# A change to a kernel

A Trainium2 kernel in raw Bass. Each change is traced through the code before it is run; then its result is given, and at the end why.

## The inputs

From the reference program:

~~~python
D_MODEL = 1024
BATCH = 1
SEQ = 1024
DEPTH = 1
D_MIX = D_MODEL
D_CONV = D_MIX // 2
CONV_GROUPS = 8
D_GLA = D_MIX - D_CONV
GLA_HEADS = 4
HEAD_V = D_GLA // GLA_HEADS
HEAD_K = HEAD_V // 2
D_GLA_K = GLA_HEADS * HEAD_K
GATE_RANK = 16
GATE_NORMALIZER = 16.0
CHUNK = 64
D_FF = 2816
CONV_WIDTH = 3
EPS = 1e-6
SPLIT_SIZES = (D_CONV, D_CONV, D_CONV,
               D_GLA_K, D_GLA_K, D_GLA, D_GLA,
               GATE_RANK, GATE_RANK)
D_IN = sum(SPLIT_SIZES)
N_MIXERS = 2
RMS_EPS = 1e-6
MLA_HEADS = 8
QK_NOPE_DIM = 128
QK_ROPE_DIM = 64
V_HEAD_DIM = 128
Q_LORA_RANK = 384
KV_LORA_RANK = 256
ROPE_THETA = 10000.0
Q_BLOCK = 128
MLA_WIDTH = MLA_HEADS * V_HEAD_DIM
MLA_QK_DIM = QK_NOPE_DIM + QK_ROPE_DIM
MLA_IN_WIDTH = Q_LORA_RANK + KV_LORA_RANK + QK_ROPE_DIM + MLA_WIDTH
HYENA_WIDTH = D_MODEL
HYENA_ORDER = 2
SHORT_CONV = 3
POS_EMB_DIM = 33
POS_BANDS = (POS_EMB_DIM - 1) // 2
FILTER_HIDDEN = 64
N_DIRS = 2
DECAY_TARGET = 1e-2
FAST_DECAY_PCT = 0.3
def setup_inputs(seed=0):
    out = dict(first_inputs(seed))
    for name, value in second_inputs(seed + 1).items():
        if name != "x":
            out[name + "_2"] = value
    return out
def setup_inputs(seed=0):
    import zlib
    import numpy as np
    out = dict(_drawn_inputs(seed))
    spreads = {}
    factors = {'gate_bias_fwd': 4.613,
     'gate_bias_bwd': 4.299,
     'l0_norm_2': 8.0,
     'l0_q_norm_2': 8.0,
     'l0_kv_norm_2': 8.0,
     'final_norm_2': 5.9}
    for name, (base, spread) in spreads.items():
        noise = np.random.default_rng([zlib.crc32(name.encode()), seed]).standard_normal(out[name].shape)
        drawn = base * np.exp(spread * noise) if base else spread * noise
        out[name] = jnp.asarray(drawn.astype(out[name].dtype))
    for name, factor in factors.items():
        out[name] = (out[name] * factor).astype(out[name].dtype)
    return out
~~~

## The kernel

This version passes the check below. Parts that the changes do not touch are left out, as marked.

~~~python
from contextlib import ExitStack
import concourse.bass as bass
from concourse import mybir
ACT = mybir.ActivationFunctionType
ALU = mybir.AluOpType
AX = mybir.AxisListType
F32 = mybir.dt.float32
F32R = mybir.dt.float32r
U8 = mybir.dt.uint8
P = 128
T = 1024
HT = 512
D = 1024
KT = D // P
TT = T // P
FF = 2816
FT = FF // P
HEADS = 4
CH = 64
NCH = T // CH
DMA = 16
# ... lines 22 to 25 left out
QT, KVT = QR // P, KVR // P
CT = QT + KVT
SOFT = (P + ROPE) ** -0.5
RING = 3
STG = 2
U_CONV = 13
U_OUT = 25
U_FF = U_OUT + 16
SP = 5
# ... lines 35 to 41 stand in the diff
DEEP = 5
BY_ACT = (1, 2, 3, *range(U_OUT + 2, U_L0 + 4), *range(U_L0 + 5, U_L0 + 14))
# ... lines 44 to 51 left out
SW_TAKEN = [(q + back, part) for q in range(SP, FT + 1) for back, part in ((-1, "C22"), (-1, "C12"), (0, "C11"))
            if SP <= q + back < FT]
# ... lines 54 to 59 stand in the diff
E_OUT = U_OUT
E_L0 = E_OUT + 2 * KT
E_LAST = E_L0 + 14
GLA_AT = {0: "scores0", 2: "scores1", 4: "keys", 6: "values", 10: "sums", 21: "output", 23: "norm"}
C_PRE, C_POST, C_FPRE, C_FPOST, C_L0, C_FIN = (KT * n for n in range(6))
# ... lines 65 to 71 left out
def block_kernel(nc, xT, w_units, cols, w_gate, cos_t, sin_t, ident_t, mask_t, outT):
    ctx = ExitStack()
    with ctx:
        def sem(name):
            return ctx.enter_context(nc.semaphore(name))
        def sb(name, shape, dt=F32):
            return ctx.enter_context(nc.sbuf_tensor(name, shape, dt))
        def over(*tensors):
            with ExitStack() as s:
                return [s.enter_context(nc.sbuf_tensor(*t)) for t in tensors]
        mix = nc.dram_tensor("mix", (12 * P, T), F32, kind="Internal").ap()
        resid1 = nc.dram_tensor("resid1", (KT, P, T), F32, kind="Internal").ap()
        resid2 = nc.dram_tensor("resid2", (KT, P, T), F32, kind="Internal").ap()
        acts = nc.dram_tensor("acts", (FT, P, T), F32, kind="Internal").ap()
# ... lines 86 to 95 left out
        wstage = sb("wstage", [P, STG, 8, P])
        wh = sb("wh", [P, RING, 8, P], F32R)
        wl = sb("wl", [P, RING, 8, P], F32R)
        rstd = sb("rstd", [P, T])
        root = sb("root", [P, T])
        sq = sb("sq", [P, 2, T])
# ... lines 102 to 105 left out
        yo, = over(("yo", [P, KT, T], F32))
        yoh, = over(("yoh", [P, KT, T], F32R))
        _f, sw3 = over(("pad12", [P, 6, T], F32), ("sw3", [P, 8, P], F32R))
# ... lines 109 to 112 left out
        hh, hl = over(("hh", [P, KT, T], F32R), ("hl", [P, KT, T], F32R))
        hhf, hlf = over(("hhf", [P, KT, T], F32), ("hlf", [P, KT, T], F32))
# ... lines 115 to 128 left out
        _w, xr = over(("pad5", [P, 12, T], F32), ("xr", [P, 2, T], F32))
        uu, t3h, t3l, t4l, t1h, t1l, cc = over(
            ("uu", [P, 2, T], F32), ("t3h", [P, 4, HT], F32R), ("t3l", [P, 4, HT], F32R), ("t4l", [P, 4, HT], F32R),
# ... lines 132 to 137 stand in the diff
            ("kph", [P, T], F32R), ("kpl", [P, T], F32R), ("cost", [P, T], F32), ("sint", [P, T], F32),
            ("cl", [P, CT, T], F32R), ("cq", [P, CT, T], F32), ("acc", [P, T], F32))
# ... lines 140 to 143 left out
        psum = ctx.enter_context(nc.psum_tensor("psum", [P, 8, HT], F32))
# ... lines 145 to 148 left out
        def bank(n):
            return psum[:, n, :]
        def slot(n):
            return psum[:, 2 * n:2 * n + 2, :].rearrange("p a b -> p (a b)")
# ... lines 153 to 159 stand in the diff
        def half_slot(n, part):
            return tuple(w[:, n % RING, 4 * part:4 * part + 4] for w in (wh, wl))
        SW_PLACES = {"P1": half_slot(2 * SP - 1, 0), "P2": half_slot(2 * SP - 1, 1),
                     "P6": half_slot(2 * SP, 0), "P5": half_slot(2 * SP, 1),
                     "P7": half_slot(2 * SP + 1, 0), "P4": half_slot(2 * SP + 1, 1), "P3": (sw3[:, 0:4], sw3[:, 4:8])}
        T0, T1 = slice(0, HT), slice(HT, T)
        SW_HIGH = {"B11": hh[:, 0:4, T0], "B21": hh[:, 4:8, T0], "B22": hh[:, 4:8, T1], "T2": hh[:, 0:4, T1],
                   "T1": t1h[:, :, :], "T3": t3h[:, :, :], "T4": yoh[:, 0:4, T0]}
        SW_LOW = {"B11": hl[:, 0:4, T0], "B21": hl[:, 4:8, T0], "B22": hl[:, 4:8, T1], "T2": hl[:, 0:4, T1],
                  "T1": t1l[:, :, :], "T3": t3l[:, :, :], "T4": t4l[:, :, :]}
        SW_FULL = {"B11": yo[:, 0:4, T0], "B21": yo[:, 4:8, T0], "B22": yo[:, 4:8, T1], "T2": yo[:, 0:4, T1],
# ... lines 171 to 181 stand in the diff
            return U_SW + SW_ORDER.index((q, kind)) + 1
        def taken_after(q, part):
            return 2 * SP + SW_TAKEN.index((q, part)) + 1
        def snapped_after(q, n):
            return 3 * (q - SP) + n + 1
        def snap_place(q, n):
            return (root[:, T0], (root[:, T1], rstd[:, T0])[(q - SP) % 2], rstd[:, T1])[n]
# ... lines 189 to 195 stand in the diff
            return w_loaded[loads(u) % STG], DMA * (loads(u) // STG + 1)
        def pair_stage(q, s):
# ... lines 198 to 207 left out
        def place(u):
            if u < U_OUT:
                return in_slot(u % RING)
            if u < U_FF + 5:
                return OUT_PLACES[u - U_OUT]
            if u < U_SW:
# ... lines 214 to 221 stand in the diff
                return None
            if U_OUT + 3 <= u < U_OUT + 7:
                return U_OUT
            if u == U_OUT + 7:
                return U_OUT + 1
            if u in (U_OUT + 8, U_OUT + 9):
                return u - 6
            if u in (U_OUT + 10, U_OUT + 11):
                return U_OUT + 1
            if U_OUT + 12 <= u < U_FF + 5:
                return u - DEEP + 1
            if U_FF + 5 <= u < U_FF + 8:
                return u - 3
            if U_SW <= u < U_DOWN:
                q, kind = SW_UNITS[u - U_SW]
# ... lines 237 to 251 stand in the diff
            if k < CT:
# ... lines 253 to 262 left out
        def last_place(m, part):
            bk = (2 * (m - (KT - 2)), 2 * (m - (KT - 2)) + 1, m - 2)[part]
# ... lines 265 to 280 left out
        w_high, w_split, w_act = sem("w_high"), sem("w_split"), sem("w_act")
        unit_done = sem("unit_done")
        col_in, const_in, tile_in = sem("col_in"), sem("const_in"), [sem(f"tile_in{k}") for k in range(KT)]
# ... lines 284 to 286 left out
        root_ready, rstd_ready, evac = sem("root_ready"), sem("rstd_ready"), sem("evac")
        go_silu, spilled = sem("go_silu"), [sem(f"spilled{j}") for j in range(3)]
# ... lines 289 to 291 left out
        q_in, k_in, v_in, g_in = sem("q_in"), sem("k_in"), sem("v_in"), [sem("g_in0"), sem("g_in1")]
# ... lines 293 to 301 left out
        acc_step, half_sum, half_root, half_rstd = sem("acc_step"), sem("half_sum"), sem("half_root"), sem("half_rstd")
        half_tile, norm_sum = sem("half_tile"), sem("norm_sum")
        xr_in = [[sem(f"xr_in{k}{half}") for half in range(2)] for k in range(2)]
        res_scaled, res_ready, res_out = sem("res_scaled"), sem("res_ready"), sem("res_out")
        sw_sum, sw_hi, sw_lo, sw_snap = sem("sw_sum"), sem("sw_hi"), sem("sw_lo"), sem("sw_snap")
        w_sum, val_taken, halves_done = sem("w_sum"), sem("val_taken"), sem("halves_done")
# ... lines 308 to 313 stand in the diff
        c_norm, c_hi, c_lo = sem("c_norm"), sem("c_hi"), sem("c_lo")
# ... lines 315 to 327 left out
        fsq_ready, facc_step, fin_ready, out_done = sem("fsq_ready"), sem("facc_step"), sem("fin_ready"), sem("out_done")
        block = ctx.enter_context(nc.Block())
# ... lines 330 to 359 left out
        def _(sync):
            def load(u, s, reuse):
                if reuse is not None:
                    sync.wait_ge(w_split, reuse)
                sync.dma_start(wstage[:, s], w_units[dram_unit(u)]).then_inc(w_loaded[s], DMA)
# ... lines 365 to 373 left out
            def load_unit(u):
                load(u, loads(u) % STG, u - STG + 1)
# ... lines 376 to 427 left out
            def move_residual(n, half, k, source, dest):
                t = slice(half * HT, half * HT + HT)
                sync.wait_ge(res_ready, halves_before(n, half) + k + 1)
# ... lines 431 to 446 stand in the diff
                move_residual(1, 1, k, xT, resid1)
                if k == 3:
                    load_unit(U_FF + 6)
            for u in range(U_FF + 7, U_SW):
# ... lines 451 to 462 stand in the diff
            for u in range(U_L0 + 7, NU):
# ... lines 464 to 473 left out
        def _(pool):
# ... lines 475 to 484 left out
            def split_one(u):
                high, low = place(u)
# ... lines 487 to 540 left out
            for h in range(HEADS - 1):
                pool.wait_ge(yb_hi, h + 1)
                pool.tensor_tensor(ybl[:, h, :], cum[:, h, :], ybh[:, h, :].bitcast(F32),
                                   ALU.subtract).then_inc(yb_lo, 1)
            for u in range(U_OUT + 3, U_FF + 4):
# ... lines 546 to 553 stand in the diff
            pool.wait_ge(unit_done, U_DOWN)
            pool.tensor_tensor(kw[:, :, :], stage(U_L0 + 4)[:, :, 0:ROPE],
                               col[:, C_L0:C_L0 + KT].unsqueeze(2).to_broadcast([P, KT, ROPE]), ALU.mult).then_inc(w_split, 1)
# ... lines 557 to 566 left out
        def _(pe):
# ... lines 568 to 616 left out
            def sum_half(half, n, summed):
                t = slice(half * HT, half * HT + HT)
                pe.wait_ge(acc_step, summed * (KT - 1))
                pe.matmul(bank(n), ones[:, :], root[:, t], start=True, stop=True).then_inc(half_sum, 1)
# ... lines 621 to 751 left out
            def next_layer(n, base, places, emptied, after, sum_bank):
                pe.wait_ge(*emptied(sum_bank))
                if n == 2:
                    norm_sum_half(n, 0, sum_bank)
# ... lines 756 to 761 stand in the diff
                        mm = half_products(bank(2 * j), places[j], k, 0, k == 0, k == KT - 1)
# ... lines 763 to 769 left out
                for bk in (1, 3, 5):
                    pe.wait_ge(*emptied(bk))
                pe.wait_ge(root_ready, 2 * n)
# ... lines 773 to 811 left out
            def product(q, kind):
# ... lines 813 to 820 left out
                elif kind == "P3":
                    pe.wait_ge(up_evac, taken_after(q, "C22"))
                else:
                    pe.wait_ge(sw_snap, snapped_after(q, ("P6", "P7", "P4").index(kind)))
                out = bank(second if kind == "P2" else third if kind in ("P5", "P3") else first)
                high, low = SW_PLACES[kind]
                xh, xl = SW_HIGH[SW_RIGHT[kind]], SW_LOW[SW_RIGHT[kind]]
                for k in range(4):
                    if q == SP and k % 2 == 0:
                        pe.wait_ge(sw_lo, made(SW_RIGHT[kind], k // 2))
                    for n, (w, x) in enumerate(((high, xh), (high, xl), (low, xh))):
                        mm = pe.matmul(out, w[:, k, :], x[:, k, :], start=kind in ("P1", "P2", "P5") and k == n == 0,
                                       stop=k == 3 and n == 2, skip_group_check=True)
# ... lines 834 to 876 stand in the diff
                for k in range(KT):
# ... lines 878 to 1075 left out
        def _(act):
# ... lines 1077 to 1086 left out
            def weight_high(u):
                act.wait_ge(*staged(u))
                if place_free(u) is not None:
                    act.wait_ge(unit_done, place_free(u))
                act.activation(place(u)[0], stage(u), ACT.Copy).then_inc(w_act, 1)
            def take_root(out, src, count, eps, signal):
                act.activation(out, src, ACT.Sqrt, bias=epsc[:, eps:eps + 1], scale=1.0 / count).then_inc(signal, 1)
            def half_roots(half, n, count):
                act.wait_ge(half_sum, count)
                take_root(root[:, half * HT:half * HT + HT], bank(n), D, 0, half_root)
# ... lines 1097 to 1200 left out
            def first_residuals(source):
                for half in range(2):
                    t = slice(half * HT, half * HT + HT)
                    for k in range(2):
                        act.dma_start(xr[:, k, t], source[k, :, t]).then_inc(xr_in[k][half], DMA)
# ... lines 1206 to 1216 left out
            def residual_tile(n, half, k, gain):
                act.wait_ge(res_ready, halves_before(n, half) + k + 1)
                high_and_square(yo[:, k, half * HT:half * HT + HT], gain, k, slice(half * HT, half * HT + HT),
                                (KT - 1) * (2 * n - 1 + half))
            def norm_root(n, half, bk):
                act.wait_ge(norm_sum, 2 * n + half)
                take_root(root[:, half * HT:half * HT + HT], bank(bk), D, 0, root_ready)
# ... lines 1224 to 1268 left out
            def ff_centre(p, s, counted):
                tap = C_CF + 6 * p + 3 * s + 1
                if s and p >= 2:
                    act.wait_ge(act_out[p % 2], DMA * (p // 2))
# ... lines 1273 to 1276 left out
            def old_centre(p, s):
                act.wait_ge(up_evac, 2 * p + s + 1)
# ... lines 1279 to 1281 left out
            def ff_silu(p):
                act.wait_ge(tap_sum, p * 4 + (2 if p < SP else 4))
                act.activation(cc[:, 0, :], cc[:, 0, :], ACT.Silu).then_inc(act_silu, 1)
# ... lines 1285 to 1299 stand in the diff
                    act.wait_ge(*f)
                for piece in range(2):
                    k = slice(2 * piece, 2 * piece + 2)
                    act.activation(SW_HIGH[name][:, k, :], SW_FULL[name][:, k, :], ACT.Copy).then_inc(sw_hi, 1)
            def product_high(q, kind):
                u = product_unit(q, kind)
                if kind in sums_of:
                    act.wait_ge(w_sum, 4 * (q - SP) + ("P5", "P6", "P7", "P3").index(kind) + 1)
                else:
                    act.wait_ge(*pair_staged(q, kind == "P4"))
                act.wait_ge(unit_done, place_free(u))
# ... lines 1311 to 1322 left out
            def value_taken(q):
                act.wait_ge(unit_done, product_done(q, "P4"))
                act.wait_ge(tap_sum, (q - 1) * 4 + (4 if q == SP else 2))
                act.activation(uu[:, 0, T0], bank(4 * (q % 2)), ACT.Copy).then_inc(val_taken, 1)
# ... lines 1327 to 1364 left out
            for q in range(SP + 1, FT):
# ... lines 1366 to 1391 left out
                    snap(q, 2)
# ... lines 1393 to 1450 stand in the diff
            for k in range(KT):
# ... lines 1452 to 1454 left out
            for n in range(CT):
# ... lines 1456 to 1458 left out
                act.activation(sq[:, n % 2, :], c_tile(n), ACT.Square).then_inc(csq_ready, 1)
# ... lines 1460 to 1616 left out
        def _(dve):
# ... lines 1618 to 1622 left out
            def half_inverse(half, count):
                dve.wait_ge(half_root, count)
                t = slice(half * HT, half * HT + HT)
                dve.reciprocal(rstd[:, t], root[:, t]).then_inc(half_rstd, 1)
# ... lines 1627 to 1779 left out
            def residual_tile(n, half, k, post, gain):
                t = slice(half * HT, half * HT + HT)
                before = halves_before(n, half)
                low = lambda k: low_of(yo[:, k, t], gain, k, t, KT + before + k + 1)
                if k == 0:
                    dve.wait_ge(half_rstd, 2 * n - 1 + half)
                dve.scalar_tensor_tensor(yo[:, k, t], yo[:, k, t], col[:, post + k:post + k + 1],
                                         rstd[:, t], ALU.mult, ALU.mult).then_inc(res_scaled, 1)
                if k:
                    low(k - 1)
                dve.wait_ge(res_scaled, before + k + 1)
                dve.wait_ge(xr_in[k % 2][half], DMA * (4 * (n - 1) + k // 2 + 1))
                dve.tensor_tensor(yo[:, k, t], yo[:, k, t], xr[:, k % 2, t], ALU.add).then_inc(res_ready, 1)
                def squares(k):
                    dve.wait_ge(sq_ready, KT + before + k + 1)
                    dve.wait_ge(sq_used, (KT - 1) * (2 * n - 1 + half) + k - 1)
                    dve.tensor_tensor(root[:, t], root[:, t], sq[:, k % 2, t], ALU.add).then_inc(sq_used, 1)
                if k > 1:
                    squares(k - 1)
                if k == KT - 1:
                    low(k)
                    squares(k)
# ... lines 1802 to 1872 left out
            def left_sums(q):
# ... lines 1874 to 1876 left out
                dve.tensor_tensor(sums_of["P5"], b[:, 0:4], b[:, 4:8], ALU.add).then_inc(w_sum, 1)
                dve.wait_ge(w_sum, 4 * (q - SP) + 1)
                dve.tensor_tensor(sums_of["P6"], sums_of["P5"], a[:, 0:4], ALU.subtract).then_inc(w_sum, 1)
                dve.tensor_tensor(sums_of["P7"], a[:, 0:4], b[:, 0:4], ALU.subtract).then_inc(w_sum, 1)
                dve.wait_ge(w_sum, 4 * (q - SP) + 2)
                dve.tensor_tensor(sums_of["P3"], a[:, 4:8], sums_of["P6"], ALU.subtract).then_inc(w_sum, 1)
            def taken_part(q, part):
                n, product, t, s = {"C11": (1, "P2", T0, 0), "C22": (2, "P5", T1, 1), "C12": (2, "P3", T1, 0)}[part]
                with_snap = {"C11": 0, "C22": 2, "C12": 1}[part]
                dve.wait_ge(unit_done, product_done(q, product))
                dve.wait_ge(sw_snap, snapped_after(q, with_snap))
# ... lines 1888 to 1898 stand in the diff
                if job == "T1":
# ... lines 1900 to 1955 left out
            for q in range(SP + 1, FT):
# ... lines 1957 to 1981 left out
                if q + 1 < FT:
# ... lines 1983 to 2024 stand in the diff
                residual_tile(2, 1, k, C_FPOST, C_L0)
# ... lines 2026 to 2029 left out
            def rotate(src, cosv, sinv, out, tmp, parts, count, signal, mid):
# ... lines 2031 to 2034 left out
                dve.tensor_tensor(out, out, tmp, ALU.add).then_inc(signal, 1)
            dve.wait_ge(unit_done, U_L0 + 1)
# ... lines 2037 to 2255 left out
def _units(np, inputs):
# ... lines 2257 to 2291 left out
        both = np.concatenate([192 * hh + P + r(a, a + ROPE // 2) for a in (0, ROPE // 2) for hh in (h, h + 1)]) \
# ... lines 2293 to 2296 left out
    for h in range(0, MH, 2):
        v = [ukv[P * kk:P * kk + P, 256 * hh + P:256 * hh + 256] for kk in range(KVT) for hh in (h, h + 1)]
# ... lines 2299 to 2305 stand in the diff
    names = ("norm_mix_pre", "norm_mix_post", "norm_ffn_pre", "norm_ffn_post", "l0_norm_2", "final_norm_2",
# ... lines 2307 to 2349 left out
~~~

## The check

Each version is built for the chip and then run in the instruction-level simulator with its race detector on. The run must end, and the outputs must be finite and agree with the reference within bounds. A version can fail by a data race, a semaphore race, a deadlock, NaN or inf, wrong values, a read of memory that it has not written, or a refusal by the build. The simulator fills memory that was never written with NaN and refuses most reads of bytes that still belong to an earlier tile. The race detector takes semaphore waits and drains, with what follows from them, as order. Queue order serves between TensorE's matmuls and transposes, except in the row-tile case below; on another engine it does not order a compute instruction's write after an earlier compute instruction's read, whatever the distance. It also counts as data races, when nothing orders them, two engines on one PSUM bank and 32-partition quadrant, reads included; two matmuls from different row tiles of one tiling mode into one bank and quadrant; and two Pool instructions in which different Q7 cores both read or both write the same 16 partitions, the cores being counted from each operand's start partition. A wait on an engine's compute instruction covers its earlier compute instructions. Most reads of SBUF or PSUM bytes last written under another tensor's name are refused, padding included.

## Change 1, to the kernel above

~~~diff
--- before.py
+++ after.py
@@ -35,7 +35,9 @@
 NS = FT - SP
 U_SW = U_FF + 2 * SP
 U_DOWN = U_SW + 7 * NS
-U_L0 = U_DOWN + 2 * FT
+DK = FT // 2
+DOWNS = 7 * DK
+U_L0 = U_DOWN + DOWNS
 U_ATT = U_L0 + 14
 U_LAST = U_ATT + 12
 NU = U_LAST + 8
@@ -54,6 +56,7 @@
 SW_TAKEN[0:2] = [(SP, "C22"), (SP, "C11")]
 SW_MADE = ("T1", "T3", "B11", "B21", "T2", "T4", "B22")
 SW_RIGHT = {"P1": "B11", "P2": "B21", "P3": "B22", "P4": "T4", "P5": "T1", "P6": "T2", "P7": "T3"}
+LEFT_AT = ((0, 0), (1, 0), (1, 1), (0, 1))
 PART = (3, 4, 0, 1, 2)
 L0_SLOTS = (0, 1, 2, 3, 0, 1, 2, 3, 0, 1, 2, 3, 0, 1)
 E_CONV = U_CONV
@@ -132,6 +135,7 @@
             ("t1h", [P, 4, HT], F32R), ("t1l", [P, 4, HT], F32R), ("cc", [P, 3, T], F32))
         _g, t3f, t4f, _h, t1f = over(("pad13", [P, 4, T], F32), ("t3f", [P, 4, HT], F32), ("t4f", [P, 4, HT], F32),
                                      ("pad14", [P, 2, T], F32), ("t1f", [P, 4, HT], F32))
+        _j, lsum = over(("pad16", [P, 8, T], F32), ("lsum", [P, 8, HT], F32))
         _x, wx = over(("pad8", [P, 8, T], F32), ("wx", [P, 4, 8, P], F32R))
         kw, = over(("kw", [P, KT, ROPE], F32))
         kph, kpl, cost, sint, cl, cq, acc = over(
@@ -153,7 +157,6 @@
         def in_slot(n):
             return wh[:, n], wl[:, n]
         EXTRA = ((wx[:, 0], wx[:, 1]), (wx[:, 2], wx[:, 3]))
-        DEEP_PLACES = (EXTRA[0], EXTRA[1], in_slot(1), in_slot(2), in_slot(0))
         OUT_PLACES = (in_slot(1), in_slot(2), in_slot(0), *((wy[:, 2 * j], wy[:, 2 * j + 1]) for j in range(4)),
                       in_slot(1), in_slot(2), in_slot(0), EXTRA[0], EXTRA[1], in_slot(1), in_slot(2), in_slot(0),
                       EXTRA[0], EXTRA[1], in_slot(1), in_slot(2), in_slot(0), EXTRA[0])
@@ -171,11 +174,34 @@
                    "T1": t1f[:, :, :], "T3": t3f[:, :, :], "T4": t4f[:, :, :]}
         sums_of = {kind: sq[:, n // 2, n % 2 * HT:n % 2 * HT + HT].rearrange("p (k m) -> p k m", k=4)
                    for n, kind in enumerate(("P5", "P6", "P7", "P3"))}
-        a_tiles = [(hh, hhf, k) for k in range(4)] + [(hl, hlf, k) for k in range(4)] \
-            + [(hh, hhf, k) for k in range(4, 8)] + [(hl, hlf, k) for k in range(4, 7)]
-        ain = [f[:, k, T1] for _w, f, k in a_tiles[0::3]]
-        ah = [r[:, k, T1] for r, _f, k in a_tiles[1::3]]
-        al = [r[:, k, T1] for r, _f, k in a_tiles[2::3]]
+        low_left = [lsum[:, p, :] if p < 8 else hhf[:, p - 4, T0] for p in range(DK)]
+        right_x = [f[:, k, T1] for f, k in [(hhf, k) for k in range(4)] + [(hlf, k) for k in range(4)]
+                   + [(hhf, k) for k in range(4, 7)]]
+        right_w = [f[:, k, T0] for f, k in [(hhf, k) for k in range(4)] + [(hlf, k) for k in range(7)]]
+        right_z = [hhf[:, 7, T1], *(hlf[:, k, T1] for k in range(4, 8)), uu[:, 0, T1], uu[:, 1, T0], uu[:, 1, T1],
+                   t4f[:, 2, :], t4f[:, 3, :], cc[:, 2, T0]]
+        ah = [*(t3h[:, i, :] for i in range(4)), t4l[:, 0, :]]
+        al = [*(t3l[:, i, :] for i in range(4)), t4l[:, 1, :]]
+        def left_place(s):
+            n, part = LEFT_AT[s % 4]
+            return tuple(w[:, n, 4 * part:4 * part + 4] for w in (wh, wl))
+        def left_stage(s):
+            n, part = LEFT_AT[s % 4]
+            return wstage[:, n, 4 * part:4 * part + 4]
+        def left_blocks(p):
+            return low_left[p].rearrange("p (k m) -> p k m", k=4)
+        def left_source(s):
+            return left_stage(s) if s // DK in (0, 5, 6) else left_blocks(s % DK)
+        def left_summed(s):
+            return 4 * NS + s - DK + 1
+        def right_source(s):
+            return (right_x, right_x, right_x, right_w, right_w, right_z, right_z)[s // DK][s % DK]
+        def right_summed(s):
+            return KT + 4 + (s - DK + 1 if s < 3 * DK else s - 2 * DK + 1)
+        def right_loaded(i):
+            return tile_in[i % DEEP], DMA * (i // DEEP + 2)
+        def down_bank(f, m):
+            return 2 * m + (f % 2 == 0)
         def product_unit(q, kind):
             return U_SW + SW_UNITS.index((q, kind))
         def product_done(q, kind):
@@ -189,7 +215,7 @@
         def made(name, piece):
             return 2 * SW_MADE.index(name) + piece + 1
         def loads(u):
-            return u if u < U_SW else u - 5 * NS
+            return u if u < U_SW else u - 5 * NS - DOWNS
         def stage(u):
             return wstage[:, loads(u) % STG]
         def staged(u):
@@ -214,8 +240,10 @@
                 return in_slot((u - U_FF + 2) % RING)
             if u < U_DOWN:
                 return SW_PLACES[SW_UNITS[u - U_SW][1]]
+            if u < U_L0:
+                return left_place(u - U_DOWN)
             if u < U_L0 + 4:
-                return DEEP_PLACES[(u - U_DOWN) % DEEP]
+                return (EXTRA[0], EXTRA[1], in_slot(2), in_slot(1))[u - U_L0]
             return in_slot(ring(u))
         def place_free(u):
             if u <= RING:
@@ -237,15 +265,19 @@
                 if q > SP:
                     return product_done(q - 1, kind)
                 return U_SW - 2 if kind in ("P1", "P2") else U_SW - 1 if kind in ("P6", "P5") else U_SW
-            if U_DOWN <= u < U_DOWN + DEEP:
-                return product_done(FT - 1, ("P5", "P5", "P5", "P4", "P2")[u - U_DOWN])
-            if U_DOWN <= u < U_L0 + 5:
-                return u - DEEP + 1
-            if u in (U_L0 + 5, U_L0 + 6):
-                return U_L0 + (3 if u == U_L0 + 5 else 4)
+            if U_DOWN <= u < U_DOWN + 4:
+                return product_done(FT - 1, ("P1", "P6", "P5", "P2")[u - U_DOWN])
+            if U_DOWN <= u < U_L0:
+                return u - 3
+            if U_L0 <= u < U_L0 + 4:
+                return (U_DOWN + 5 * DK, U_DOWN + 5 * DK, U_DOWN, U_L0 - 2)[u - U_L0]
+            if u in (U_L0 + 5, U_L0 + 6, U_L0 + 7):
+                return U_L0 + (0, 4, 3)[u - U_L0 - 5]
             return u - RING + 1
         def dram_unit(u):
-            return u if u < U_OUT + KT else u - KT if u < U_SW else u - KT - 5 * NS - (FT if u >= U_DOWN + FT else 0)
+            return u if u < U_OUT + KT else u - KT if u < U_SW else u - KT - 5 * NS - (DOWNS - FT)
+        def dram_down(p, part):
+            return w_units[U_DOWN - KT - 5 * NS + p][:, 4 * part:4 * part + 4]
         def halves_before(n, half):
             return 2 * KT * (n - 1) + KT * half
         def head_parts(k):
@@ -308,6 +340,12 @@
         up_evac, tap_sum, act_silu, a_mul = sem("up_evac"), sem("tap_sum"), sem("act_silu"), sem("a_mul")
         act_out = [sem(f"act_out{j}") for j in range(2)]
         a_hi, a_lo, down_done = sem("a_hi"), sem("a_lo"), sem("down_done")
+        last_right = sem("last_right")
+        left_in, block_in = (q_in, k_in, v_in, const_in), spilled
+        def left_loaded(s):
+            return left_in[s % 4], DMA * ((2 * HEADS, 2 * HEADS, HEADS, 3)[s % 4] + s // 4 + 1)
+        def block_loaded(j):
+            return block_in[j % 3], DMA * (HEADS + j // 3 + 1)
         y_even, y_odd = sem("y_even"), sem("y_odd")
         rope_in, rope_part, kp_sum, kp_hi, kp_lo = sem("rope_in"), sem("rope_part"), sem("kp_sum"), sem("kp_hi"), sem("kp_lo")
         csq_ready, cacc_step, csum_done, c_root, c_rstd = sem("csq_ready"), sem("cacc_step"), sem("csum_done"), sem("c_root"), sem("c_rstd")
@@ -431,16 +469,44 @@
                 sync.dma_start(dest[k, :, t], yo[:, k, t]).then_inc(res_out, DMA)
                 if k + 2 < KT:
                     sync.dma_start(xr[:, k % 2, t], source[k + 2, :, t]).then_inc(xr_in[k % 2][half], DMA)
-            def load_activation(i):
-                half, p = i // FT, i % FT
-                t = slice(half * HT, half * HT + HT)
-                if half == 0:
-                    sync.wait_ge(act_out[p % 2], DMA * (p // 2 + 1))
+            def load_left(s):
+                f, p = divmod(s, DK)
+                part, upper = ((0, 0), (1, 1), (0, 0), (0, 1), (0, 0), (0, 1), (1, 1))[f]
+                if s < 4:
+                    sync.wait_ge(w_split, product_unit(FT - 1, "P4") + 1)
+                elif (s - 4) // DK in (0, 5, 6):
+                    sync.wait_ge(w_split, U_DOWN + s - 4 + 1)
+                else:
+                    sync.wait_ge(w_sum, left_summed(s - 4))
+                sync.dma_start(left_stage(s), dram_down(DK * upper + p, part)).then_inc(left_in[s % 4], DMA)
+            def load_block(j):
+                p = j % DK
+                if j >= 3:
+                    sync.wait_ge(*block_loaded(j - 3))
+                if j < DK:
+                    sync.wait_ge(unit_done, product_done(FT - 1, "P5") if p < 8 else product_done(FT - 1, "P2"))
+                else:
+                    sync.wait_ge(w_split, U_DOWN + 3 * DK + p + 1)
+                sync.dma_start(left_blocks(p), dram_down(p, 1)).then_inc(block_in[j % 3], DMA)
+            def load_right(i):
+                n, p = divmod(i, DK)
                 if i >= DEEP:
-                    sync.wait_ge(a_lo, i - DEEP + 1)
+                    sync.wait_ge(*right_loaded(i - DEEP))
+                if n == 0:
+                    sync.wait_ge(unit_done, product_done(FT - 1, "P6") if p < 8 else U_DOWN)
+                elif n == 1:
+                    sync.wait_ge(unit_done, U_DOWN)
+                    if p == 5:
+                        sync.wait_ge(tap_sum, 4 * FT)
+                    if p == DK - 1:
+                        sync.wait_ge(act_out[1], DMA * (FT // 2))
+                elif n == 2:
+                    sync.wait_ge(act_out[(DK + p) % 2], DMA * ((DK + p) // 2 + 1))
                 else:
-                    sync.wait_ge(unit_done, product_done(FT - 1, "P6") if i < 3 else U_DOWN)
-                sync.dma_start(ain[i % DEEP], acts[p, :, t]).then_inc(tile_in[i % DEEP], DMA)
+                    sync.wait_ge(sw_sum, right_summed(4 * DK + p))
+                source, half = ((p, 1), (p, 0), (DK + p, 0), (DK + p, 1))[n]
+                sync.dma_start((right_x, right_z, right_w, right_z)[n][p], acts[source, :, half * HT:half * HT + HT])\
+                    .then_inc(tile_in[i % DEEP], DMA)
             for u in range(U_OUT + 5, U_FF + 6):
                 load_unit(u)
             for k in range(KT):
@@ -451,12 +517,22 @@
                 load_unit(u)
             for q in range(SP, FT):
                 load_pair(q)
-            for i in range(2 * FT):
-                load_activation(i)
-                load_unit(U_DOWN + i)
-                if FT + 9 <= i < FT + 9 + KT:
-                    move_residual(2, 0, i - FT - 9, resid1, resid2)
-            for u in range(U_L0, U_L0 + 7):
+            load_right(0)
+            load_right(1)
+            for s in range(DOWNS):
+                load_left(s)
+                if s + 2 < DK:
+                    load_right(s + 2)
+                if s < DK:
+                    load_block(s)
+                if 5 <= s < 5 + 2 * DK:
+                    load_right(DK + s - 5)
+                if 3 * DK + 5 <= s < 4 * DK + 5:
+                    load_block(DK + s - 3 * DK - 5)
+                if 4 * DK + 5 <= s < 5 * DK + 5:
+                    load_right(3 * DK + s - 4 * DK - 5)
+            load(U_L0, loads(U_L0) % STG, U_L0 - 2)
+            for u in range(U_L0 + 1, U_L0 + 7):
                 load_unit(u)
             for k in range(KT):
                 move_residual(2, 1, k, resid1, resid2)
@@ -546,8 +622,19 @@
                 split_one(u)
             pool.wait_ge(half_root, 2)
             split_one(U_FF + 4)
+            def left_low(s):
+                pool.wait_ge(w_act, BY_ACT.index(U_DOWN + s) + 1)
+                high, low = left_place(s)
+                pool.tensor_tensor(low, left_source(s), high.bitcast(F32), ALU.subtract).then_inc(w_split, 1)
+            def last_right_sum(p):
+                pool.wait_ge(a_lo, 5 * DK + p + 1)
+                pool.tensor_tensor(right_z[p], right_z[p], right_x[p], ALU.subtract).then_inc(last_right, 1)
             pool.wait_ge(w_split, U_DOWN)
-            for u in range(U_DOWN, U_L0 + 4):
+            for s in range(DOWNS):
+                left_low(s)
+                if 5 * DK + 4 <= s < 6 * DK + 4:
+                    last_right_sum(s - 5 * DK - 4)
+            for u in range(U_L0, U_L0 + 4):
                 split_one(u)
             pool.wait_ge(half_root, 4)
             pool.wait_ge(*staged(U_L0 + 4))
@@ -756,6 +843,8 @@
                 for j in range(4):
                     pe.wait_ge(w_split, base + j + 1)
                     pe.wait_ge(*emptied(2 * j))
+                    if n == 2 and j == 3:
+                        pe.wait_ge(root_ready, 2 * n)
                     for k in range(KT):
                         if n == 1 and j == 0:
                             pe.wait_ge(h_lo, KT + k + 1)
@@ -834,43 +923,43 @@
                 mm.then_inc(unit_done, 1)
             for q, kind in SW_ORDER:
                 product(q, kind)
-            def down(half, k, tiles):
-                i = half * FT + k
-                high, low = DEEP_PLACES[i % DEEP]
-                for m in tiles:
+            def down_free(f, m):
+                if f == 0:
+                    pe.wait_ge(up_evac, taken_after(FT - 1, "C11"))
+                elif f == 1:
+                    pe.wait_ge(val_taken, NS)
+                    pe.wait_ge(up_evac, taken_after(FT - 1, "C12"))
+                elif f < 5:
+                    pe.wait_ge(y_even, 4 * (f - 2) + m + 1)
+                else:
+                    pe.wait_ge(y_odd, 4 * (f - 5) + m + 1)
+                if (f, m) == (6, 3):
+                    pe.wait_ge(half_root, 3)
+            def down(s):
+                f, p = divmod(s, DK)
+                high, low = left_place(s)
+                pe.wait_ge(w_split, U_DOWN + s + 1)
+                pe.wait_ge(a_lo, s + 1)
+                for m in range(4):
+                    if p == 0:
+                        down_free(f, m)
                     for n, (w, x) in enumerate(((high, ah), (high, al), (low, ah))):
-                        mm = pe.matmul(bank(m), w[:, m, :], x[i % DEEP], start=k == 0 and n == 0,
-                                       stop=k == FT - 1 and n == 2)
-                    if m == KT - 1:
+                        mm = pe.matmul(bank(down_bank(f, m)), w[:, m, :], x[s % DEEP],
+                                       start=(f in (0, 1, 5) or (f, m) == (6, 3)) and p == n == 0, stop=p == DK - 1 and n == 2,
+                                       skip_group_check=True)
+                    if m == 3:
                         mm.then_inc(unit_done, 1)
-                    elif k == FT - 1:
+                    elif p == DK - 1:
                         mm.then_inc(down_done, 1)
-            for half in range(2):
-                for k in range(FT):
-                    pe.wait_ge(w_split, U_DOWN + half * FT + k + 1)
-                    pe.wait_ge(a_lo, half * FT + k + 1)
-                    if half and k == 2:
-                        down(1, 2, range(4))
-                        pe.wait_ge(y_odd, 4)
-                        sum_half(0, KT - 1, 3)
-                        down(1, 2, range(4, KT - 1))
-                    elif k:
-                        down(half, k, range(KT - 1) if half and k < 3 else range(KT))
-                    else:
-                        for m in range(KT - 1 if half else KT):
-                            if half:
-                                pe.wait_ge(*((y_odd, m // 2 + 1) if m % 2 else (y_even, m // 2 + 1)))
-                            else:
-                                pe.wait_ge(up_evac, taken_after(FT - 1, "C12") if m == 4 * ((FT - 1) % 2) + 2
-                                           else taken_after(FT - 1, "C11"))
-                                pe.wait_ge(val_taken, NS if m == 4 * ((FT - 1) % 2) else NS - 1)
-                            down(half, 0, [m])
-                    if half and k == 2:
-                        pe.wait_ge(half_root, 3)
-                        for late in range(3):
-                            down(1, late, [KT - 1])
+            for s in range(DOWNS):
+                down(s)
+                if s == 5 * DK + 3:
+                    pe.wait_ge(y_odd, 8)
+                    pe.wait_ge(y_even, 13)
+                    sum_half(0, KT - 1, 3)
             next_layer(2, U_L0, [place(U_L0 + j) for j in range(4)],
-                       lambda bk: (y_odd, 4 + bk // 2 + 1) if bk % 2 else (y_even, 4 + bk // 2 + 1), (0, 5), 1)
+                       lambda bk: (y_odd, 8 + bk // 2 + 1) if bk % 2 == 0 else ((y_even, 14 + bk // 4) if bk // 2 % 2 == 0 else (y_odd, 13 + bk // 4)),
+                       (0, 5), 6)
             def rope_key():
                 pe.wait_ge(w_split, U_L0 + 5)
                 pe.wait_ge(root_ready, 5)
@@ -1285,15 +1374,28 @@
             def ff_store(p):
                 act.wait_ge(a_mul, p + 1)
                 act.dma_start(acts[p], cc[:, 1 + p % 2, :]).then_inc(act_out[p % 2], DMA)
-            def down_parts(i, weight_last=False):
-                if not weight_last:
-                    weight_high(U_DOWN + i)
-                act.wait_ge(tile_in[i % DEEP], DMA * (i // DEEP + 2))
-                act.wait_ge(unit_done, U_DOWN + i - DEEP + 1 if i >= DEEP else
-                            product_done(FT - 1, "P6") if i < 3 else U_DOWN)
-                act.activation(ah[i % DEEP], ain[i % DEEP], ACT.Copy).then_inc(a_hi, 1)
-                if weight_last:
-                    weight_high(U_DOWN + i)
+            def left_high(s):
+                u = U_DOWN + s
+                if s // DK in (0, 5, 6):
+                    act.wait_ge(*left_loaded(s))
+                else:
+                    act.wait_ge(w_sum, left_summed(s))
+                act.wait_ge(unit_done, place_free(u))
+                act.activation(left_place(s)[0], left_source(s), ACT.Copy).then_inc(w_act, 1)
+            def right_half_high(s):
+                f, p = divmod(s, DK)
+                if f in (0, 3, 5):
+                    act.wait_ge(*right_loaded((0, None, None, 2 * DK, None, 3 * DK)[f] + p))
+                elif f == 6:
+                    act.wait_ge(last_right, p + 1)
+                else:
+                    act.wait_ge(sw_sum, right_summed(s))
+                act.wait_ge(unit_done, U_DOWN + s - DEEP + 1 if s >= DEEP else
+                            product_done(FT - 1, "P7" if s < 4 else "P4"))
+                act.activation(ah[s % DEEP], right_source(s), ACT.Copy).then_inc(a_hi, 1)
+            def down_parts(s):
+                right_half_high(s)
+                left_high(s)
             def right_high(name, after, *free):
                 act.wait_ge(sw_sum, after)
                 for f in free:
@@ -1393,58 +1495,78 @@
                 ff_silu(q - 1)
             snap(FT - 1, 2)
             down_parts(0)
+            down_parts(1)
+            value_taken(FT - 1)
+            down_parts(2)
             ff_store(FT - 2)
-            value_taken(FT - 1)
             sw_centre(FT - 1, 1)
-            down_parts(1)
+            down_parts(3)
             sw_centre(FT - 1, 0)
-            down_parts(2)
+            down_parts(4)
             ff_silu(FT - 1)
-            down_parts(3)
+            down_parts(5)
+            down_parts(6)
             ff_store(FT - 1)
-            down_parts(4)
-            def down_tiles(half):
+            def phase_done(f, m):
+                act.wait_ge(*((down_done, 3 * f + m + 1) if m < 3 else (unit_done, U_DOWN + DK * (f + 1))))
+            def taken(f, m):
+                to = (m, T1) if f == 0 else (4 + m, T0) if f == 1 else (m, T0) if f == 2 else (4 + m, T1)
+                phase_done(f, m)
+                act.activation(yo[:, to[0], to[1]], bank(down_bank(f, m)), ACT.Copy).then_inc(y_even, 1)
+            def squared(half, m):
                 t = slice(half * HT, half * HT + HT)
-                def taken(m):
-                    act.wait_ge(*((down_done, half * (KT - 1) + m + 1)))
-                    act.activation(yo[:, m, t], bank(m), ACT.Copy).then_inc(y_even, 1)
-                def squared(m):
-                    if m % 2:
-                        act.wait_ge(y_odd, half * 4 + m // 2 + 1)
-                    else:
-                        act.wait_ge(y_even, half * 4 + m // 2 + 1)
-                    if m >= 3:
-                        act.wait_ge(acc_step, (KT - 1) * (2 + half) + m - 2)
-                    act.activation(sq[:, m % 2, t] if m else root[:, t], yo[:, m, t], ACT.Square).then_inc(fsq_ready, 1)
-                for m in range(0, KT, 2):
-                    taken(m)
-                    if half and m < 6:
-                        squared(m // 2)
-                for m in range(3 if half else 0, KT):
-                    squared(m)
-            for i in range(DEEP, 2 * DEEP):
-                down_parts(i)
-            act.wait_ge(res_out, 2 * KT * DMA)
+                if m < 4:
+                    act.wait_ge(y_odd, 8 * half + m + 1)
+                elif not half:
+                    act.wait_ge(y_odd, m + 1)
+                else:
+                    act.wait_ge(*((y_odd, 13 + (m - 4) // 2) if m % 2 else (y_even, 14 + (m - 4) // 2)))
+                if m >= 3:
+                    act.wait_ge(acc_step, (KT - 1) * (2 + half) + m - 2)
+                act.activation(sq[:, m % 2, t] if m else root[:, t], yo[:, m, t], ACT.Square).then_inc(fsq_ready, 1)
+            def residual_moved(k):
+                residual_tile(2, 0, k, C_L0)
+                act.dma_start(resid2[k, :, T0], yo[:, k, T0]).then_inc(res_out, DMA)
+                if k + 2 < KT:
+                    act.dma_start(xr[:, k % 2, T0], resid1[k + 2, :, T0]).then_inc(xr_in[k % 2][0], DMA)
+            for s in range(7, DOWNS):
+                down_parts(s)
+                f, p = divmod(s, DK)
+                if f in (1, 2, 3) and p in (4, 5):
+                    for m in ((0, 1), (2, 3))[p - 4]:
+                        taken(f - 1, m)
+                if s == 2 * DK:
+                    act.wait_ge(res_out, 2 * KT * DMA)
+                    for j in range(2):
+                        act.wait_ge(act_out[j], FT // 2 * DMA)
+                    first_residuals(resid1)
+                if f == 4 and p in (6, 7, 8, 9):
+                    squared(0, p - 6)
+                if s == 5 * DK + 3:
+                    taken(4, 3)
+                    squared(0, 4)
+                    squared(0, 5)
+                if s == 5 * DK + 4:
+                    squared(0, 6)
+                    squared(0, 7)
+                if s == 5 * DK + 6:
+                    half_roots(0, KT - 1, 3)
+                if 5 * DK + 7 <= s < 5 * DK + 7 + KT:
+                    residual_moved(s - 5 * DK - 7)
+                if f == 6 and p in (6, 7, 8, 9):
+                    squared(1, p - 6)
             for j in range(2):
-                act.wait_ge(act_out[j], FT // 2 * DMA)
-            first_residuals(resid1)
-            for i in range(2 * DEEP, FT + 4):
-                down_parts(i)
-            down_tiles(0)
-            down_parts(FT + 4)
-            half_roots(0, KT - 1, 3)
-            for i in range(FT + 5, FT + 8):
-                down_parts(i)
-            for k in range(KT):
-                down_parts(FT + 8 + k, True)
-                residual_tile(2, 0, k, C_L0)
-            for i in range(FT + 16, 2 * FT):
-                down_parts(i)
-            for j in range(4):
                 weight_high(U_L0 + j)
-            down_tiles(1)
-            norm_root(2, 0, 1)
+            taken(6, 0)
+            squared(1, 4)
+            taken(6, 2)
+            squared(1, 5)
+            squared(1, 6)
+            squared(1, 7)
+            weight_high(U_L0 + 2)
+            norm_root(2, 0, 6)
             half_roots(1, 7, 4)
+            weight_high(U_L0 + 3)
             act.wait_ge(unit_done, U_L0)
             act.dma_start(cost[:, :], cos_t).then_inc(rope_in, DMA)
             act.dma_start(sint[:, :], sin_t).then_inc(rope_in, DMA)
@@ -1888,11 +2010,34 @@
                 dve.wait_ge(tap_sum, (q - 1) * 4 + (4 if s == (q == SP) else 2))
                 dve.tensor_tensor(uu[:, 1 - s, t], bank(4 * (q % 2) + n), snap_place(q, with_snap),
                                   ALU.add).then_inc(up_evac, 1)
-            def a_low(i):
-                dve.wait_ge(a_hi, i + 1)
-                dve.wait_ge(unit_done, U_DOWN + i - DEEP + 1 if i >= DEEP else
-                            product_done(FT - 1, "P6") if i < 2 else U_DOWN)
-                dve.tensor_tensor(al[i % DEEP], ain[i % DEEP], f32(ah[i % DEEP]), ALU.subtract).then_inc(a_lo, 1)
+            def left_sum(s):
+                f, p = divmod(s, DK)
+                block, raw = left_blocks(p), left_stage(s)
+                if f in (1, 4):
+                    j = p if f == 1 else DK + p
+                    dve.wait_ge(*block_loaded(j))
+                else:
+                    dve.wait_ge(w_split, U_DOWN + s - DK + 1)
+                dve.wait_ge(*left_loaded(s))
+                if f == 1:
+                    dve.tensor_tensor(block, block, raw, ALU.add).then_inc(w_sum, 1)
+                elif f == 2:
+                    dve.tensor_tensor(block, block, raw, ALU.subtract).then_inc(w_sum, 1)
+                else:
+                    dve.tensor_tensor(block, raw, block, ALU.subtract).then_inc(w_sum, 1)
+            def half_sums(s):
+                f, p = divmod(s, DK)
+                if 1 <= f <= 4:
+                    left_sum(s)
+                if f in (1, 2):
+                    dve.wait_ge(*right_loaded(f * DK + p))
+                    dve.tensor_tensor(right_x[p], (right_z, right_w)[f - 1][p], right_x[p], ALU.subtract).then_inc(sw_sum, 1)
+                elif f == 4:
+                    dve.tensor_tensor(right_w[p], right_w[p], right_z[p], ALU.subtract).then_inc(sw_sum, 1)
+            def a_low(s):
+                half_sums(s + 2)
+                dve.wait_ge(a_hi, s + 1)
+                dve.tensor_tensor(al[s % DEEP], right_source(s), f32(ah[s % DEEP]), ALU.subtract).then_inc(a_lo, 1)
             LATER = (((0, 1, 2, 3), (4, 5, 6, 7)), ("T1", "T3"), ("T2", "T1 low"), ("T4", "T3 low"))
             def later(job):
                 b = SW_FULL
@@ -1983,42 +2128,62 @@
                     left_sums(q + 1)
             taken_part(FT - 1, "C22")
             a_low(0)
+            a_low(1)
             taken_part(FT - 1, "C12")
-            a_low(1)
+            a_low(2)
             taps(FT - 1, 1, 0)
+            a_low(3)
             taps(FT - 1, 0, 1)
-            a_low(2)
+            a_low(4)
+            a_low(5)
             gated_unit(FT - 1)
-            a_low(3)
-            def down_tiles(half):
+            a_low(6)
+            def phase_done(f, m):
+                dve.wait_ge(*((down_done, 3 * f + m + 1) if m < 3 else (unit_done, U_DOWN + DK * (f + 1))))
+            def joined(f, m):
+                k, t, before = {3: (m, T0, 8 + m), 4: (4 + m, T0, 4 + m), 5: (m, T1, m)}[f]
+                phase_done(f, m)
+                dve.wait_ge(y_even, before + 1)
+                dve.tensor_tensor(yo[:, k, t], yo[:, k, t], bank(down_bank(f, m)), ALU.add).then_inc(y_odd, 1)
+            def added(half, m):
                 t = slice(half * HT, half * HT + HT)
-                def taken(m):
-                    dve.wait_ge(*((down_done, half * (KT - 1) + m + 1) if m < KT - 1 else (unit_done, U_DOWN + (1 + half) * FT)))
-                    dve.tensor_copy(yo[:, m, t], bank(m)).then_inc(y_odd, 1)
-                def added(m):
-                    dve.wait_ge(fsq_ready, half * KT + m + 1)
-                    if m > 1:
-                        dve.wait_ge(acc_step, (KT - 1) * (2 + half) + m - 1)
-                    dve.tensor_tensor(root[:, t], root[:, t], sq[:, m % 2, t], ALU.add).then_inc(acc_step, 1)
-                for m in range(1, KT, 2):
-                    taken(m)
-                    if half and m in (3, 5):
-                        added(m // 2)
-                for m in range(3 if half else 1, KT):
-                    added(m)
-            for i in range(4, FT + 4):
-                a_low(i)
-            down_tiles(0)
-            a_low(FT + 4)
-            half_inverse(0, 3)
-            for i in range(FT + 5, FT + 8):
-                a_low(i)
-            for k in range(KT):
-                a_low(FT + 8 + k)
-                residual_tile(2, 0, k, C_FPOST, C_L0)
-            for i in range(FT + 16, 2 * FT):
-                a_low(i)
-            down_tiles(1)
+                dve.wait_ge(fsq_ready, half * KT + m + 1)
+                if m > 1:
+                    dve.wait_ge(acc_step, (KT - 1) * (2 + half) + m - 1)
+                dve.tensor_tensor(root[:, t], root[:, t], sq[:, m % 2, t], ALU.add).then_inc(acc_step, 1)
+            for s in range(7, DOWNS):
+                a_low(s)
+                f, p = divmod(s, DK)
+                if f == 4 and p in (4, 5):
+                    for m in ((0, 1), (2, 3))[p - 4]:
+                        joined(3, m)
+                if f == 4 and p in (8, 9, 10):
+                    added(0, p - 7)
+                if s == 5 * DK + 3:
+                    for m in range(4):
+                        joined(4, m)
+                if s == 5 * DK + 4:
+                    added(0, 4)
+                    added(0, 5)
+                if s == 5 * DK + 5:
+                    added(0, 6)
+                    added(0, 7)
+                if s == 5 * DK + 6:
+                    half_inverse(0, 3)
+                if 5 * DK + 7 <= s < 5 * DK + 7 + KT:
+                    residual_tile(2, 0, s - 5 * DK - 7, C_FPOST, C_L0)
+                if s == 6 * DK + 4:
+                    for m in range(4):
+                        joined(5, m)
+                if f == 6 and p in (8, 9, 10):
+                    added(1, p - 7)
+            phase_done(6, 1)
+            dve.tensor_copy(yo[:, 5, T1], bank(down_bank(6, 1))).then_inc(y_odd, 1)
+            phase_done(6, 3)
+            dve.wait_ge(y_even, 13)
+            dve.tensor_tensor(yo[:, 7, T1], yo[:, 7, T1], bank(down_bank(6, 3)), ALU.add).then_inc(y_odd, 1)
+            for m in range(4, KT):
+                added(1, m)
             norm_inverse(2, 0)
             half_inverse(1, 4)
             for k in range(KT):
@@ -2299,7 +2464,7 @@
         out += [head(h), blocks(v + v), head(h + 1)]
     w = inputs["l0_w_out_2"]
     out += [up(w, r(P * m, P * m + P)) for m in range(KT)]
-    assert len(out) == NU - FT - KT - 5 * NS
+    assert len(out) == NU - (DOWNS - FT) - KT - 5 * NS
     return np.ascontiguousarray(np.stack(out))
 def _columns(np, inputs):
     t = lambda a: a.reshape(-1, P).T
~~~

### Trace

1. Hunks in order.
- Constants: `DK = 11`, `DOWNS = 77`, `U_L0 = U_DOWN + 77`; `LEFT_AT`.
- `lsum` over 8T..12T; `DEEP_PLACES` removed.
- Places: `low_left`, `right_x`, `right_w`, `right_z`, `ah`/`al` in t3h, t3l, t4l; `down_bank(f, m) = 2*m + (f % 2 == 0)`.
- `loads`, `place`, `place_free`, `dram_unit` renumbered; `last_right` added; q_in, k_in, v_in, const_in and spilled reused.
- Sync: `load_left`, `load_block`, `load_right`.
- Pool: `left_low`, `last_right_sum`.
- PE: seven phases `down(s)`; `next_layer` gets new bank gates.
- ACT: `left_high`, `right_half_high`, `taken`, `squared`, `residual_moved`.
- DVE: `left_sum`, `half_sums`, `joined`, `added`.
- `_units`: assertion count.

2. Is the algebra right? Call the left blocks A11, A12 (rows 0-3) and A21, A22, and the right blocks B11, B12 (T0, T1), B21, B22. f0 is A11·B12. f1: S1=A21+A22 times B11-B12. f2: S2=S1-A11 times T2=B21-B11+B12. f3: A12-S2 times B21. f4: A11-A21 times B21-B11. f5: A12·B22. f6: A22·(B22-T2). This is Winograd's form with the columns swapped. Odd banks hold P1, then U2, then U3, then U3+f6; even banks hold P5, then P5+P3, then P2. `taken`, `joined` and DVE's copy and add at the end build yo[m,T1]=P1+P2, yo[m,T0]=U2+P5+P3, yo[4+m,T0]=P5+U3, and yo[4+m,T1]=U3+f6. Bank 7 restarts at (6,3), so U3 is copied by `taken(4, 3)` and added at the end. Values close.

3. Start flags: f 0, 1, 5 and (6,3) start at p=0. f2, f3, f4 and the rest of f6 accumulate. The Trainium skill says that written-bits stay set until the next first matmul in that bank and that engine reads leave them alone. It closes.

4. Left places: s=0..3 land in slot 0 part 0, slot 1 part 0, slot 1 part 1, slot 0 part 1. Those are P1, P6, P5, P2, which is what `place_free` awaits. Later `u - 3` means that unit s-4 is complete. Stage reuse: `load_left(15)` waits `left_summed(11)`, and raw phases wait on `w_split`. For s<4 the wait is P4's split; whether it covers the last DVE sum depends on the unit order, which is left out.

5. Overlays: uu 0-2T, t3h 2-4T, t3l 4-6T, t4l/t4f 6-8T, t1h/t1l 8-12T, cc from 12T. lsum is 8-12T, the bytes of T1, free after P5. wx has the same bytes; `U_L0` and `U_L0+1` wait `U_DOWN + 5*DK`, when lsum is dead. `low_left[8..10]` is hhf[4..6,T0], B21's high part, freed by P2. right_w uses hhf[0..3,T0] and hlf[0..6,T0]; right_x and right_z use T1 halves, uu, t4f[2..3] and cc[2,T0]. xr is 12T..14T, so cc[2] is outside it. `low_left`, `right_x`, `right_w` and `right_z` are DMA-written before they are read. It closes.

6. DRAM reads: `load_right(0)` no longer waits on `act_out` for acts[0..10]. `ff_centre` waits `act_out` before it reuses cc, so those stores finished well before product P6 of q=21 on the printed helper. The rest of that chain is left out.

7. Stage numbering: U_SW=51 and NS=17 give loads(U_L0)=85, slot 1. `U_L0-2` covers s=74, the last user of slot 1 (s=73, 74). The next load waits `U_L0`. DRAM count: NU-(77-22)-KT-5NS matches `dram_unit`. BY_ACT stays in ascending order. It closes.

8. Does the queue deadlock? `a_low(9)` needs `left_sum(11)`; `load_left(11)` needs the split of s=7, which needs unit s=3. A middle trip: `a_low(42)` needs raw 44 and block 11; load 44 waits the sum of 40, made in `a_low(38)`. At s=58 PE needs `acc_step` 21, made by DVE at s=60. ACT at s=60 needs only `U_DOWN+57`, already given by unit 56. ACT squares 6 and 7 wait 18 and 19, which DVE's additions 4 and 5 at s=59 supply. No cycle.

9. PSUM gates on PE: f2 waits y_even 1..4, f3 5..8, f4 9..12, f5 y_odd 1..4, f6 y_odd 5..8. Counts: `taken` for f=0, 1, 2 gives 12, `taken(4, 3)` gives 13. `joined` gives 4, 8, 12. Every matmul follows its bank's readers. `sum_half(0, KT - 1, 3)` into bank 7 waits both `y_odd, 8` and `y_even, 13`.

10. Why two waits there? Bank 7 has two readers after f4. ACT at s=58 runs `taken(4, 3)`: `act.activation(yo[:, to[0], to[1]], bank(down_bank(f, m)), ACT.Copy)`, with down_bank(4,3)=7. DVE at s=58 runs `joined(4, 3)`: `dve.tensor_tensor(..., bank(down_bank(f, m)), ALU.add)`, also bank 7, all 128 partitions. Is either ordered after the other?

11. DVE's waits before that read: `phase_done(4, 3)` = unit_done ≥ U_DOWN+55, and y_even ≥ before+1 = 4+3+1 = 8. y_even 8 is `taken(1, 3)`; the copy of bank 7 gives 13. `a_low(58)` waits a_hi 59, raised in `down_parts(58)`, before `taken(4, 3)` in ACT's program. a_hi 60, which would cover the copy, is first awaited in `a_low(59)`, after `joined(4, 3)`.

12. ACT's waits before its read: `phase_done(4, 3)`, the same unit_done. Its last y_odd wait was `squared(0, 3)`, y_odd ≥ 4. y_odd 8 is only awaited by `squared(0, 7)` at s=59. unit_done waits reach 56 to 58, and PE unit 58 does not wait y_odd 8; that wait stands after `down(58)`. acc_step there is 15 or less, given before s=58. No path in either direction.

13. So two engines read bank 7, quadrants 0 to 3, with no order. The Trainium skill says that ScalarE read with VectorE read on one bank and quadrant collides, and asks for a semaphore guard by bank. The check counts reads too.

14. Other pairs: `joined(3, m)` reads even banks after y_even 9+m, with no ACT reader there. `taken(6, 0)`, `taken(6, 2)` on ACT use banks 1 and 5; DVE's copy and final add use 3 and 7. `norm_root(2, 0, 6)` reads bank 6 after PE's y_odd 12. `half_roots(0, KT - 1, 3)` reads bank 7 after PE's sum, itself after both readers. Those close.

15. `last_right_sum(p)` waits a_lo 5DK+p+1, which covers the ACT and DVE reads of right_z[p]. Residual writes to hh[T0] from s=62 follow unit_done U_DOWN+58, so right_w and low_left are dead. These close.

16. Weighing: algebra, counts and queue order hold as far as printed. The missing order between `taken(4, 3)` and `joined(4, 3)` on bank 7 exists on every schedule as an absent edge. It is met in phase f5, before any output. The forecast is a PSUM bank conflict reported as a data race.

Verdict before the run: it fails with a data race (chance of passing: 6 in 100).

### Result

The version failed with a data race.

~~~text
PsumBankConflict: PSUM bank conflict (core 0): DVE READ(psum) and the earlier Activation READ(psum) both use PSUM bank 7, partitions 0-31, and nothing orders them: the earlier instruction is Activation instruction #643 and engine DVE is only synchronized with Activation instructions through #641.
Prior Instruction I-11469 : ACT Activation wait:S[unit_done]>=225 out=[dt.float32@yo_set+7680:[[8192, 128], [1, 512]]] in=[dt.float32@psum_set+3584:[[4096, 128], [1, 512]], 0, 1, 0] func=ActivationFunctionType.Copy  update:S[y_even]++1
Current Instruction I-14457 : DVE TensorTensor wait:S[y_even]>=8 out=[dt.float32@yo_set+7168:[[8192, 128], [1, 512]]] in=[dt.float32@yo_set+7168:[[8192, 128], [1, 512]], dt.float32@psum_set+3584:[[4096, 128], [1, 512]]] op=AluOpType.add  update:S[y_odd]++1
~~~

## Trying a fix

Steps 10 to 13 found it: the Activation read of bank 7 is `taken(4, 3)` and the DVE read is `joined(4, 3)`, whose `y_even` wait of 8 stops short of that copy's increment, the 13th. The repair raises this one wait to 13.

~~~diff
--- before.py
+++ after.py
@@ -2144,5 +2144,5 @@
                 k, t, before = {3: (m, T0, 8 + m), 4: (4 + m, T0, 4 + m), 5: (m, T1, m)}[f]
                 phase_done(f, m)
-                dve.wait_ge(y_even, before + 1)
+                dve.wait_ge(y_even, 13 if (f, m) == (4, 3) else before + 1)
                 dve.tensor_tensor(yo[:, k, t], yo[:, k, t], bank(down_bank(f, m)), ALU.add).then_inc(y_odd, 1)
             def added(half, m):
~~~

Only `taken(4, 3)` brings `y_even` to 13, so its read of bank 7 now ends before `joined(4, 3)` starts. In ACT's program that copy precedes `squared(0, 4)` and needs nothing from `joined(4, ...)`, so the longer wait closes no cycle. No count changes. The remaining risk is a later fault that the early stop hid, around the residual tiles or `next_layer`, whose lines are partly left out. Chance of passing: 77 in 100.

The patched version passed the check.

The run confirms that the wait for `y_even` 13 cures the fault: the two reads of bank 7 are now ordered, and no second fault showed. The patched version was not run on a chip. Since `y_odd` 8 now implies that copy, the `y_even, 13` wait before `sum_half` on PE is redundant but harmless.

## Why change 1 failed

The deciding rule is that two engines on one PSUM bank and quadrant need an order between them even when both only read; a shared wait on the producing matmul gives none. It is in the check's text and on the PSUM page of the Trainium skill. That page measured colliding ScalarE and VectorE reads mostly returning wrong data, with status 1004, so on a chip the values could be wrong where the two reads overlap.

Before the change the old `down_tiles` kept the evacuations apart: ACT took the even banks and DVE the odd ones.

The trace in hindsight. The forecast was right. Steps 10 to 13 decided it.

Step 12 has one false count, "unit_done waits reach 56 to 58". Before `taken(4, 3)` at s = 58, ACT's waits are U_DOWN+54 (58-5+1), U_DOWN+55 from `place_free` (u - 3), and U_DOWN+55 from `phase_done`. The largest is 55, and the conclusion stands.

The pass of the patched version settles in the simulator the doubts on deadlock, values and stage reuse. Steps 4 and 6 rested partly on left-out lines: the unit order behind P4's split, and the chain from the `act_out` waits.

To carry over. When a change lets two engines access the same PSUM bank and 32-partition quadrant, check that semaphore waits, directly or through other engines, order the two accesses, even if both are reads; a shared wait on the producing matmul orders neither read against the other.
